# A change to a kernel

A Trainium2 kernel in raw Bass. Each change is traced through the code before it is run; then its result is given, and at the end why.

## The inputs

From the reference program:

~~~python
D_MODEL = 1024
BATCH = 1
SEQ = 128
DEPTH = 2
DEC_BATCH = 1
DEC_SEQ = 256
PAST_LEN = 128
GRID_W = 64
HEAD_DIM = 64
N_Q_HEADS = 8
N_KV_HEADS = 2
Q_PER_KV = N_Q_HEADS // N_KV_HEADS
Q_W = N_Q_HEADS * HEAD_DIM
KV_W = N_KV_HEADS * HEAD_DIM
CONV_CH = D_MODEL // 2
CONV_K = 31
CONV_PAD = CONV_K // 2
MIX_WIDTH = Q_W + CONV_CH
IN_COLS = Q_W + 2 * KV_W + 2 * CONV_CH
AXIS_PAIRS = HEAD_DIM // 4
ROPE_THETA = 10000.0
Q_BLOCK = 128
N_EXPERTS = 16
N_GROUPS = 4
EXPERTS_PER_GROUP = N_EXPERTS // N_GROUPS
TOP_K = 2
D_FF_EXPERT = 512
EPS = 1e-6
kernel_name = 'hybrid_diffusion_attn_conformer_moe_step'
_drawn_inputs = setup_inputs
def setup_inputs(seed: int = 0) -> dict:
    key = jax.random.key(seed)
    ks = jax.random.split(key, 24)
    f32 = jnp.float32
    nrm = lambda k, shape, s: jax.random.normal(k, shape, f32) * s
    return {
        'x_prompt': nrm(ks[0], (BATCH, SEQ, D_MODEL), 1.0),
        'x_sample': nrm(ks[1], (DEC_BATCH, DEC_SEQ, D_MODEL), 1.0),
        'cache_k': nrm(ks[2], (DEC_BATCH, DEPTH, PAST_LEN, N_KV_HEADS, HEAD_DIM), 1.0),
        'cache_v': nrm(ks[3], (DEC_BATCH, DEPTH, PAST_LEN, N_KV_HEADS, HEAD_DIM), 1.0),
        'c': nrm(ks[4], (DEC_BATCH, D_MODEL), 1.0),
        'c_ctx': nrm(ks[5], (D_MODEL,), 1.0),
        'w_mod': nrm(ks[6], (DEPTH, D_MODEL, 6 * D_MODEL), 0.5 * D_MODEL ** -0.5),
        'b_mod': nrm(ks[7], (DEPTH, 6 * D_MODEL), 0.02),
        'norm1_g': 1.0 + nrm(ks[8], (DEPTH, D_MODEL), 0.02),
        'norm2_g': 1.0 + nrm(ks[9], (DEPTH, D_MODEL), 0.02),
        'w_in': nrm(ks[10], (DEPTH, D_MODEL, IN_COLS), D_MODEL ** -0.5),
        'q_norm_g': 1.0 + nrm(ks[11], (DEPTH, HEAD_DIM), 0.02),
        'k_norm_g': 1.0 + nrm(ks[12], (DEPTH, HEAD_DIM), 0.02),
        'conv_dw_w': nrm(ks[13], (DEPTH, CONV_K, CONV_CH), CONV_K ** -0.5),
        'conv_dw_b': nrm(ks[14], (DEPTH, CONV_CH), 0.02),
        'conv_ln_g': 1.0 + nrm(ks[15], (DEPTH, CONV_CH), 0.02),
        'conv_ln_b': nrm(ks[16], (DEPTH, CONV_CH), 0.02),
        'w_out': nrm(ks[17], (DEPTH, MIX_WIDTH, D_MODEL), MIX_WIDTH ** -0.5),
        'w_router': nrm(ks[18], (D_MODEL, N_EXPERTS), D_MODEL ** -0.5),
        'b_router': nrm(ks[19], (N_EXPERTS,), 0.01),
        'w_gate': nrm(ks[20], (DEPTH, N_EXPERTS, D_MODEL, D_FF_EXPERT), D_MODEL ** -0.5),
        'w_up': nrm(ks[21], (DEPTH, N_EXPERTS, D_MODEL, D_FF_EXPERT), D_MODEL ** -0.5),
        'w_down': nrm(ks[22], (DEPTH, N_EXPERTS, D_FF_EXPERT, D_MODEL), D_FF_EXPERT ** -0.5),
    }
def setup_inputs(seed=0):
    import zlib
    import numpy as np
    out = dict(_drawn_inputs(seed))
    spreads = {}
    factors = {'norm1_g': 2.955,
     'q_norm_g': 8.0,
     'k_norm_g': 3.035,
     'conv_dw_b': 3.196,
     'conv_ln_g': 6.242,
     'conv_ln_b': 5.532,
     'cache_k': 8.0,
     'cache_v': 8.0}
    for name, (base, spread) in spreads.items():
        noise = np.random.default_rng([zlib.crc32(name.encode()), seed]).standard_normal(out[name].shape)
        drawn = base * np.exp(spread * noise) if base else spread * noise
        out[name] = __import__('jax').numpy.asarray(drawn.astype(out[name].dtype))
    for name, factor in factors.items():
        out[name] = (out[name] * factor).astype(out[name].dtype)
    return out
~~~

## The kernel

This version passes the check below. Parts that the changes do not touch are left out, as marked.

~~~python
from contextlib import ExitStack
import concourse.bass as bass
from concourse import mybir
ALU = mybir.AluOpType
ACT = mybir.ActivationFunctionType
AX = mybir.AxisListType
F32 = mybir.dt.float32
I32 = mybir.dt.int32
U32 = mybir.dt.uint32
P = 128
D = 1024
KD = D // P
LAYERS = 2
TILES = 3
HEADS, KV_HEADS, HD = 8, 2, 64
PAIRS = HEADS // KV_HEADS
QW, KVW = HEADS * HD, KV_HEADS * HD
CH = 512
CM = CH // P
TAPS = 31
PAD = TAPS // 2
CONV_W = 3 * P + 4 * PAD
CONV_OFF = [0, P + 2 * PAD, 2 * P + 2 * PAD]
E = 16
GROUPS = 4
EPG = E // GROUPS
FF = 512
KF = FF // P
# ... lines 29 to 34 stand in the diff
_n = MOD1
for _l in range(LAYERS):
    MOD_A.append(0 if _l == 0 else MOD_G[_l - 1] + MODC - MOD2)
    MOD_N.append(_n)
    IN_AT.append(MOD_N[_l] + MODN - MOD1)
    MOD_B.append(IN_AT[_l] + 4)
    OUT_AT.append(MOD_B[_l] + MOD2 - MODN)
    MOD_G.append(OUT_AT[_l] + 2)
    EXP_AT.append(MOD_G[_l] + MODC - MOD2 + (MOD1 if _l + 1 < LAYERS else 0))
# ... lines 44 to 47 left out
V_CHUNK = [0, 2, 3]
LOGITS = [4, 7, 4]
BACK = [4, 3, 7]
# ... lines 51 to 56 left out
XT, GATE, UP, HT, YB = 0, 2, 3, 4, 5
class Steps:
    def __init__(self, eng, sem):
        self.eng, self.sem, self.n = eng, sem, 0
    def link(self, ins):
        self.mark(ins)
        self.eng.wait_ge(self.sem, self.n)
# ... lines 64 to 68 left out
def slot_of(n):
    return n % SLOTS
def uses(n):
    return n // SLOTS + 1
def mod_item(l, c):
    if c < MOD1:
        return MOD_A[l] + c
    if c < MODN:
        return MOD_N[l] + c - MOD1
    return MOD_B[l] + c - MODN if c < MOD2 else MOD_G[l] + c - MOD2
def mod_bank(l, c):
    if c < MOD1:
        return c if l == 0 else (7, 3, 2, 7)[c]
    return (4, 7, 0, 1, 0, 0, 3, 2)[c - MOD1]
HEAD_FILL = [(8 + hd // 4, hd % 4 * (KD // 4), (hd % 4 + 1) * (KD // 4)) for hd in range(HEADS)]
# ... lines 84 to 91 left out
def build(nc, x_prompt, x_sample, cache_k, cache_v, c, c_ctx, w_mod, b_mod, norm1_g, norm2_g, w_in, q_norm_g,
          k_norm_g, conv_dw_w, conv_dw_b, conv_ln_g, conv_ln_b, w_out, w_router, b_router, w_gate, w_up, w_down,
          table, y_prompt, y_sample, new_k, new_v):
    mod_dram = nc.dram_tensor("mod_rows", (2, 6 * D), F32, kind="Internal").ap()
    h2_dram = nc.dram_tensor("h2_rows", (CAP, D), F32, kind="Internal").ap()
    slot_dram = nc.dram_tensor("slot_tokens", (E * CAP, 1), F32, kind="Internal").ap()
    y_dram = nc.dram_tensor("expert_rows", (E * CAP, D), F32, kind="Internal").ap()
    with ExitStack() as ctx:
        ctx.enter_context(nc.allow_non_contiguous_dma(reason="small parameter rows"))
        def sb(name, shape, dt=F32):
            return ctx.enter_context(nc.sbuf_tensor(name, shape, dt))
        def sem(name):
            return ctx.enter_context(nc.semaphore(name))
        ps = ctx.enter_context(nc.psum_tensor("ps", [P, 8, 512], F32))
        ring = sb("ring", [P, SLOTS, KD * SEG])
        x = sb("x", [P, TILES, D])
        shiftB = sb("shiftB", [P, 2, D])
        scaleB = sb("scaleB", [P, 2, D])
        gateB = sb("gateB", [P, 2, D])
        h = sb("h", [P, TILES, D])
        hT = sb("hT", [P, TILES, KD, P])
        table_sb = sb("table_sb", [P, table.shape[1]])
        wr = sb("wr", [P, KD, E])
        br = sb("br", [P, E])
        cc = sb("cc", [P, 2, KD])
        cs = sb("cs", [P, 2, KD])
        qkg = sb("qkg", [P, 2, HD])
        lnB = sb("lnB", [P, 2, CH])
        convw = sb("convw", [P, CM, TAPS + 1])
        stat = sb("stat", [P, 64])
        half_neg = sb("half_neg", [P, 16])
        slot_rows_sb = sb("slot_rows_sb", [E * TILES, P])
        route = sb("route", [P, TILES, E])
        gates = sb("gates", [P, TILES, 2])
# ... lines 126 to 132 stand in the diff
            nonlocal o
            o += n
            return scr[:, o - n:o]
        qk = cut(TILES * 640).rearrange("p (t n) -> p t n", t=TILES)
        tmp = cut(2 * 640).rearrange("p (t n) -> p t n", t=2)
# ... lines 138 to 141 left out
        assert o >= 5120 + (MOD1 + 2) * SEG
        qk_sq = scr[:, TILES * 640 + 2 * 640:2 * TILES * 640 + 2 * 640].rearrange("p (t n) -> p t n", t=TILES)
        vall = cut(4 * KVW).rearrange("p (c n) -> p c n", c=4)
        ck = cut(KVW)
        sg = cut(CH)
        assert o <= 9712
# ... lines 148 to 156 stand in the diff
        hid = cut(FF)
        hidT = cut(FF)
        ybuf = cut(D)
        ov_a = cut(D)
        ov_b = cut(D)
# ... lines 162 to 170 left out
        ident, tri, ones = col(P), col(P), col(P)
# ... lines 172 to 177 left out
        rowB_in = sem("rowB_in"); gain_in = sem("gain_in"); small_in = sem("small_in")
        modA_st = sem("modA_st"); modB_st = sem("modB_st"); modG_st = sem("modG_st"); rowC_in = sem("rowC_in")
        modC_st = sem("modC_st"); rowG_in = sem("rowG_in"); rowA_in = sem("rowA_in")
# ... lines 181 to 189 left out
        first_bc_ps = sem("first_bc_ps")
# ... lines 191 to 195 left out
        cs_ready = sem("cs_ready"); first_shift = sem("first_shift"); mod_taken = sem("mod_taken")
        mod_done = sem("mod_done"); ln_norm = sem("ln_norm")
# ... lines 198 to 218 left out
        w_mod_v = w_mod.rearrange("l (p k) n -> l p k n", k=KD)
        w_in_v = w_in.rearrange("l (p k) n -> l p k n", k=KD)
        w_out_v = w_out.rearrange("l (k p) n -> l p k n", k=KD)
        w_gate_v = w_gate.rearrange("l e (p k) n -> l e p k n", k=KD)
        w_up_v = w_up.rearrange("l e (p k) n -> l e p k n", k=KD)
# ... lines 224 to 226 left out
        def slot_w(s, n=SEG):
            return ring[:, s, 0:KD * n].rearrange("p (k n) -> p k n", k=KD)
# ... lines 229 to 234 left out
        def _(sp):
            def load(n, src, size=SEG):
                if past(n // SLOTS):
                    sp.wait_ge(slot_used[slot_of(n)], n // SLOTS)
                sp.dma_start(slot_w(slot_of(n), size), src).then_inc(slot_loaded[slot_of(n)], 16)
            def load_mod(l, c):
                load(mod_item(l, c), w_mod_v[l, :, :, c * SEG:(c + 1) * SEG])
            sp.dma_start(cc[:, 0, :], c_ctx.rearrange("(p k) -> p k", k=KD)).then_inc(c_in, 16)
            sp.dma_start(cc[:, 1, :], c[0].rearrange("(p k) -> p k", k=KD)).then_inc(c_in, 16)
            half = KD // 2
            sp.dma_start(slot_w(0)[:, 0:half, :], w_mod_v[0, :, 0:half, 0:SEG]).then_inc(first_half, 16)
            sp.dma_start(slot_w(0)[:, half:KD, :], w_mod_v[0, :, half:KD, 0:SEG]).then_inc(slot_loaded[0], 16)
            for c_ in range(1, MOD1):
                load_mod(0, c_)
            sp.dma_start(x[:, 0, :], x_prompt[0]).then_inc(x_in, 16)
            sp.dma_start(x[:, 1:3, :], x_sample[0].rearrange("(t p) n -> p t n", p=P)).then_inc(x_in, 16)
            for l in range(LAYERS):
                for c_ in range(MOD1, MODN):
                    load_mod(l, c_)
# ... lines 254 to 257 left out
                for c_ in range(MODN, MOD2):
                    load_mod(l, c_)
                for n in range(2):
                    load(OUT_AT[l] + n, w_out_v[l, :, :, n * SEG:(n + 1) * SEG])
                for c_ in range(MOD2, MODC):
                    load_mod(l, c_)
                if l + 1 < LAYERS:
                    for c_ in range(MOD1):
                        load_mod(l + 1, c_)
                with sp.Fori(0, E // 2) as i:
                    for j in range(2):
                        for m, w in enumerate((w_gate_v, w_up_v, w_down_v)):
                            n = EXP_AT[l] + 3 * j + m
                            s = slot_of(n)
                            sp.wait_ge(slot_used[s], i + n // SLOTS)
                            src = w[bass.ds(l, 1), bass.ds(i * 2 + j, 1)]
                            if m < 2:
                                sp.dma_start(slot_w(s), src.rearrange("l e p k n -> (l e p) k n"))\
                                    .then_inc(slot_loaded[s], 16)
                            else:
                                sp.dma_start(ring[:, s, 0:KF * D], src.rearrange("l e p n -> (l e p) n"))\
# ... lines 279 to 284 left out
        def overflow(eng, l, e, run, signals):
            at = (l * E + e) * 2
            n = eng.value_load(count[0:1, bass.ds(e, 1)], min_val=0, max_val=CAP)
            def skip(first, tiles):
                for s, by in signals:
                    if past(first):
                        eng.wait_ge(s, first * by)
                    eng.sem_inc(s, by * tiles)
            with eng.If(n > P):
                run(1, at)
                with eng.If(n > 2 * P):
                    run(2, at + 1)
                with eng.Else():
                    skip(at + 1, 1)
            with eng.Else():
                skip(at, 2)
        @block.gpsimd
        def _(pool):
# ... lines 303 to 312 left out
            def rstd(out, in_, n, scale, eps):
                step.link(g.tensor_scalar(out, in_, scale, eps, ALU.mult, ALU.add))
                return g.tensor_tensor(out, out, half_neg[:, 0:n], ALU.pow)
            def spread(dst, j, s):
                pool.dma_start(dst, mod_dram[:, j * D:(j + 1) * D].partition_broadcast(P)).then_inc(s, 16)
            def norm_rstd(which, l, t):
                pool.wait_ge(sumsq, l * 6 + which * 3 + t + 1)
# ... lines 320 to 331 stand in the diff
                if l:
# ... lines 333 to 340 stand in the diff
                if l == 0:
                    for n in range(4):
                        for t in range(1, TILES):
# ... lines 344 to 354 stand in the diff
                    step.link(g.tensor_scalar(stats(QKR + HEADS, 2), stats(QKSS + HEADS, 2), 1.0 / HD, EPS,
                                              ALU.mult, ALU.add))
                    g.tensor_tensor(stats(QKR, 10), stats(QKR, 10), half_neg[:, 0:10], ALU.pow).then_inc(qk_rstd, 1)
                    if t == 0:
                        pool.wait_ge(rope_ready, l * 3 + 1)
                        pool.wait_ge(proj_taken, l * 9 + taken(3, 0))
                        pool.dma_start(new_k[:, l].rearrange("b s h d -> (b s) (h d)"),
                                       qk[:, 0, QW:QW + KVW]).then_inc(cache_st, 16)
# ... lines 363 to 372 stand in the diff
                    pool.wait_ge(ln_norm, l * 3 + t + 1)
                    step.link(g.tensor_tensor(z, z, lnB[:, 0, :], ALU.mult))
                    g.tensor_tensor(z, z, lnB[:, 1, :], ALU.add).then_inc(ln_out, 1)
                def ln_silu(t):
                    pool.wait_ge(ln_sig, l * 3 + t + 1)
                    g.tensor_tensor(h[:, t, CH:D], h[:, t, CH:D], sg, ALU.mult).then_inc(mix_ready, 1)
                for t in range(TILES):
                    pool.wait_ge(ln_var, l * 3 + t + 1)
                    rstd(stats(LNR, 1), stats(LNV + 1, 1), 1, 1.0, EPS).then_inc(ln_rstd, 1)
                    ln_affine(t)
# ... lines 383 to 395 stand in the diff
                                            out_offset=bass.IndirectOffsetOnAxis(ap=pick[:, n:n + 1], axis=0),
                                            in_=tok_id[:, n // 2:n // 2 + 1], in_offset=None).then_inc(scatter_st, 16)
                pool.wait_ge(scatter_st, (l + 1) * (2 * TILES * 16))
                pool.dma_start(slot_rows_sb[:, :], slot_rows).then_inc(slots_in, 16)
                pool.wait_ge(slots_ready, l + 1)
                def gather(e):
                    pool.indirect_dma_start(out=xs[:, e % 2, :], out_offset=None, in_=h2_dram,
                                            in_offset=bass.IndirectOffsetOnAxis(
                                                ap=slot_tok[:, e * TILES:e * TILES + 1], axis=0))\
                        .then_inc(gathered[e % 2], 16)
                pool.wait_ge(h2_st, (l + 1) * (TILES * 16))
# ... lines 407 to 414 stand in the diff
                for e in range(E):
                    def run(t, at):
                        if past(at):
                            pool.wait_ge(ov_hT, at)
                        pool.indirect_dma_start(out=ov_a, out_offset=None, in_=h2_dram,
# ... lines 420 to 436 left out
        def proj_wait(eng, l, c, t):
            if t < 2:
                eng.wait_ge(proj_ps, l * 8 + [p for p in PROJ if p[1] < 2].index((c, t)) + 1)
            else:
                eng.wait_ge(slot_used[slot_of(IN_AT[l] + c)], uses(IN_AT[l] + c))
        def outp_wait(eng, l, n, t):
            if t < 2:
                eng.wait_ge(outp_ps, l * 4 + 2 * t + n + 1)
            else:
                eng.wait_ge(slot_used[slot_of(OUT_AT[l] + n)], uses(OUT_AT[l] + n))
        @block.scalar
# ... lines 448 to 455 stand in the diff
                act.dma_start(ck, cache_k[:, l].rearrange("b s h d -> (b s) (h d)")).then_inc(small_in, 16)
                act.dma_start(qkg[:, 0, :], q_norm_g[l:l + 1, :].broadcast_to([P, HD])).then_inc(small_in, 16)
                act.dma_start(qkg[:, 1, :], k_norm_g[l:l + 1, :].broadcast_to([P, HD])).then_inc(small_in, 16)
                act.dma_start(lnB[:, 0, :], conv_ln_g[l:l + 1, :].broadcast_to([P, CH])).then_inc(small_in, 16)
                act.dma_start(lnB[:, 1, :], conv_ln_b[l:l + 1, :].broadcast_to([P, CH])).then_inc(small_in, 16)
            act.dma_start(table_sb[:, :], table).then_inc(table_in, 16)
            act.wait_ge(c_in, 32)
            a.activation(cs[:, :, :], cc[:, :, :], ACT.Sigmoid).then_inc(c_sig, 1)
            act.dma_start(wr[:, :, :], w_router.rearrange("(p k) e -> p k e", k=KD)).then_inc(router_in, 16)
# ... lines 465 to 470 left out
            for l in range(LAYERS):
                def square_sum(t):
                    a.activation(h[:, t, :], x[:, t, :], ACT.Square, accum_out=stats(SS1 + t)).then_inc(sumsq, 1)
                def take_hT(which, t):
                    for n in range(2 * t, 2 * t + 2):
                        act.wait_ge(hT_ps, l * 18 + which * 6 + n + 1)
                        a.copy(hT[:, n // 2, 4 * (n % 2):4 * (n % 2) + 4, :].rearrange("p k n -> p (k n)"),
# ... lines 478 to 485 left out
                if l == 0:
                    for n in range(4):
                        act.wait_ge(first_bc_ps, n + 1)
                        a.copy(scaleB[:, n // 2, n % 2 * SEG:(n % 2 + 1) * SEG], ps[:, 4 + (n + 1) % 4, :]).then_inc(first_scale, 1)
                for t in range(TILES):
                    take_hT(0, t)
                def take_mixT(t, half):
                    n = 3 * half + t
                    act.wait_ge(hT_ps, l * 18 + 6 + n + 1)
                    a.copy(hT[:, t, 4 * half:4 * half + 4, :].rearrange("p k n -> p (k n)"), ps[:, n % 4, :])\
# ... lines 496 to 554 left out
                for t in range(TILES):
# ... lines 556 to 558 left out
                    a.activation(sg, h[:, t, CH:D], ACT.Sigmoid).then_inc(ln_sig, 1)
# ... lines 560 to 572 left out
                def take_y(k, i, j):
# ... lines 574 to 576 left out
                    a.copy(ybuf[:, 0:SEG], ps[:, YB, :])
                    act.wait_ge(slot_used[slot_of(EXP_AT[l] + 3 * j + 2)], i + uses(EXP_AT[l] + 3 * j + 2))
                    a.copy(ybuf[:, SEG:D], ps[:, YB + 1, :]).then_inc(y_taken, 1)
# ... lines 580 to 603 left out
                    expert(i, 1, False)
                take_y(E - 1, E // 2 - 1, 1)
            for t in range(TILES):
                scale_pick(LAYERS - 1, t)
        @block.vector
        def _(dve):
# ... lines 610 to 636 stand in the diff
                    if c % 2:
                        ins.then_inc(mod_done, 1)
            def combine(l, t):
                dve.wait_ge(bcG_in, l * 32 + 32)
                a0, a1 = pick_buf[t]
                dve.wait_ge(picked[t], (l + 1) * 32)
                dve.wait_ge(scaled, l * TILES + t + 1)
                step.link(v.scalar_tensor_tensor(a0, a1, gates[:, t, 1:2], a0, ALU.mult, ALU.add))
                step.link(v.tensor_tensor(a0, a0, gateB[:, group(t), :], ALU.mult))
                v.tensor_tensor(x[:, t, :], x[:, t, :], a0, ALU.add).then_inc(combined, 1)
            for c_ in range(MOD1 + 1):
                mod_take(0, c_)
            for n in range(4):
                dve.wait_ge(first_bc_ps, 4 + n + 1)
                v.tensor_copy(shiftB[:, n // 2, n % 2 * SEG:(n % 2 + 1) * SEG], ps[:, n, :]).then_inc(first_shift, 1)
# ... lines 652 to 655 left out
            for l in range(LAYERS):
                def norm(which, t):
# ... lines 658 to 660 left out
                    step.link(v.scalar_tensor_tensor(h[:, t, :], x[:, t, :], stats(R1 + t), scaleB[:, group(t), :],
                                                     ALU.mult, ALU.mult))
                    v.tensor_tensor(h[:, t, :], h[:, t, :], shiftB[:, group(t), :], ALU.add).then_inc(h_ready, 1)
                if l:
                    mod_take(l, MOD1)
                    mod_take(l, MOD1 + 1)
# ... lines 667 to 673 left out
                if l == 0:
                    mod_take(l, MOD1 + 1)
                def conv_input(t):
                    proj_wait(dve, l, 1, t)
                    dve.wait_ge(proj_taken, l * 9 + taken(0, t))
                    v.tensor_tensor(h[:, t, 0:CH], ps[:, proj_bank(1, t), :], h[:, t, 0:CH], ALU.mult)\
                        .then_inc(z_ready, 1)
                def tap(part_, k, first=False):
                    o0, n = (CONV_OFF[0], P) if part_ == 0 else (CONV_OFF[1], 2 * P)
                    for m in range(CM):
# ... lines 684 to 686 left out
                        if first:
                            v.tensor_scalar(out, span, w, convw[:, m, TAPS:TAPS + 1], ALU.mult, ALU.add)\
                                .then_inc(conv_step[part_], 1)
                        else:
                            dve.wait_ge(conv_step[part_], (l * TAPS + k - 1) * CM + m + 1)
                            v.scalar_tensor_tensor(out, span, w, out, ALU.mult, ALU.add).then_inc(conv_step[part_], 1)
# ... lines 693 to 707 left out
                def table_b(ap, n):
                    return ap.unsqueeze(1).broadcast_to([P, n, HD])
                def rope(t):
# ... lines 711 to 714 left out
                    v.tensor_reduce(stats(QKSS, 10), heads(qk_sq[:, t, :]), AX.X, ALU.add).then_inc(qk_ss, 1)
                    tap(1, ROPE_AT[t])
                    dve.wait_ge(qk_rstd, l * 3 + t + 1)
                    step.link(v.tensor_tensor(heads(qk[:, t, :]), heads(qk[:, t, :]),
                                              stats(QKR, 10).unsqueeze(2).broadcast_to([P, 10, HD]), ALU.mult))
# ... lines 720 to 724 left out
                    if t == 0:
                        qg = qkg[:, 0, :].unsqueeze(1).broadcast_to([P, PAIRS, HD])
                        for gg in range(KV_HEADS):
                            v.tensor_tensor(q_out[:, gg], grouped(q)[:, gg], qg, ALU.mult)
                        v.tensor_tensor(heads(kk), heads(kk), table_b(qkg[:, 1, :], 2), ALU.mult).then_inc(rope_ready, 1)
                        return
                    step.mark(v.tensor_tensor(heads(q), heads(q), table_b(qkg[:, 0, :], HEADS), ALU.mult))
                    step.link(v.tensor_tensor(heads(kk), heads(kk), table_b(qkg[:, 1, :], 2), ALU.mult))
                    step.mark(v.tensor_tensor(heads(tmp[:, 0, :]), heads(qk[:, t, :]), table_b(ropeC[:, t - 1, :], 10),
                                              ALU.mult))
                    def axes(ap, half):
                        return ap.rearrange("p (h a s f) -> p h a s f", a=2, s=2, f=16)[:, :, :, half, :]
                    for half in range(2):
                        sin = ropeS[:, t - 1, :].rearrange("p (a s f) -> p a s f", a=2, s=2)[:, :, half, :]
                        ins = v.tensor_tensor(axes(tmp[:, 1, :], half), axes(qk[:, t, :], 1 - half),
                                              sin.unsqueeze(1).broadcast_to([P, 10, 2, 16]), ALU.mult)
                        (step.link if half else step.mark)(ins)
                    for gg in range(KV_HEADS):
                        v.tensor_tensor(q_out[:, gg], grouped(tmp[:, 0, 0:QW])[:, gg], grouped(tmp[:, 1, 0:QW])[:, gg],
                                        ALU.add)
                    v.tensor_tensor(kk, tmp[:, 0, QW:QW + KVW], tmp[:, 1, QW:QW + KVW], ALU.add).then_inc(rope_ready, 1)
# ... lines 746 to 758 left out
                def head_output(hd):
# ... lines 760 to 762 left out
                    v.tensor_tensor(h[:, :, hd * HD:(hd + 1) * HD],
                                    ps[:, 7, 0:TILES * HD].rearrange("p (t d) -> p t d", d=HD),
                                    stats(RI, TILES).unsqueeze(2).broadcast_to([P, TILES, HD]), ALU.mult)\
# ... lines 766 to 770 left out
                def ln_normalize(t):
                    dve.wait_ge(ln_rstd, l * 3 + t + 1)
                    v.tensor_scalar(h[:, t, CH:D], ps[:, BACK[t], :], stats(LNV), stats(LNR), ALU.subtract, ALU.mult)\
                        .then_inc(ln_norm, 1)
                score_max(0)
                for hd in range(HEADS):
# ... lines 777 to 783 left out
                    if HEAD_FILL[hd][2] == KD:
# ... lines 785 to 795 left out
                for t in range(TILES):
                    for n in range(2):
                        u = 2 * t + n
                        outp_wait(dve, l, n, t)
                        cols = slice(n * SEG, (n + 1) * SEG)
                        if u >= 2:
                            dve.wait_ge(resid, l * 6 + u - 1)
                        step.link(v.tensor_tensor(part[:, u % 2, :], ps[:, out_bank(t, n), :], gateB[:, group(t), cols],
                                                  ALU.mult))
                        v.tensor_tensor(x[:, t, cols], x[:, t, cols], part[:, u % 2, :], ALU.add).then_inc(resid, 1)
# ... lines 806 to 819 left out
                def beats(out_gt, out_eq, scores, n, m):
                    sv = scores.rearrange("p (n m) -> p n m", m=m)
                    mine = sv.unsqueeze(3).broadcast_to([P, n, m, m])
                    other = sv.unsqueeze(2).broadcast_to([P, n, m, m])
                    ov = [a_[:, 0:n * m * m].rearrange("p (n i j) -> p n i j", i=m, j=m) for a_ in (out_gt, out_eq)]
                    before = tie.rearrange("p (i j) -> p i j", i=m).unsqueeze(1).broadcast_to([P, n, m, m])
                    step.mark(v.tensor_tensor(ov[0], other, mine, ALU.is_gt))
                    step.link(v.tensor_tensor(ov[1], other, mine, ALU.is_equal))
                    step.link(v.tensor_tensor(ov[1], ov[1], before, ALU.mult))
                    step.link(v.tensor_tensor(out_gt[:, 0:n * m * m], out_gt[:, 0:n * m * m], out_eq[:, 0:n * m * m],
                                              ALU.add))
                    return out_gt[:, 0:n * m * m].rearrange("p (n j) -> p n j", j=m)
                dve.wait_ge(score_ready, l * 3 + 3)
                step.link(v.tensor_tensor(by_tile(sb_), route[:, :, :], br[:, :].unsqueeze(1).broadcast_to([P, TILES, E]),
                                          ALU.add))
                step.link(v.tensor_reduce(rank, beats(gt, eq, sb_, NG, EPG), AX.X, ALU.add))
                step.link(v.tensor_scalar(top, rank, 2.0, None, ALU.is_lt))
                step.link(v.tensor_tensor(pm, top, sb_, ALU.mult))
                step.link(v.tensor_reduce(gs, pm.rearrange("p (n m) -> p n m", m=EPG), AX.X, ALU.add))
                step.link(v.tensor_reduce(grank, beats(gt, eq, gs, TILES, GROUPS), AX.X, ALU.add))
                step.link(v.tensor_scalar(gsel, grank, 1.0, None, ALU.is_lt))
                v.tensor_tensor(sel.rearrange("p (n m) -> p n m", m=EPG), top.rearrange("p (n m) -> p n m", m=EPG),
                                gsel.unsqueeze(2).broadcast_to([P, NG, EPG]), ALU.mult).then_inc(sel_ready, 1)
                dve.wait_ge(pos_ps, l + 1)
                step.link(v.tensor_tensor(by_tile(pm), by_tile(ps[:, 5, 0:NE]),
                                          slot_base.unsqueeze(1).broadcast_to([P, TILES, E]), ALU.add))
                step.link(v.tensor_tensor(pm, pm, sel, ALU.mult))
                step.mark(v.tensor_reduce(pmax, by_tile(pm), AX.X, ALU.max))
                step.link(v.tensor_reduce(psum, by_tile(pm), AX.X, ALU.add))
# ... lines 849 to 854 left out
                step.mark(v.tensor_tensor(by_tile(hi), by_tile(pm), pmax.unsqueeze(2).broadcast_to([P, TILES, E]),
                                          ALU.is_equal))
                step.link(v.tensor_tensor(sw, s_flat, sel, ALU.mult))
                step.link(v.tensor_reduce(wsum, by_tile(sw), AX.X, ALU.add))
                step.mark(v.reciprocal(wr_, wsum))
                step.link(v.tensor_tensor(lo, sel, hi, ALU.subtract))
                step.mark(v.tensor_tensor(lo, lo, sw, ALU.mult))
                step.link(v.tensor_tensor(hi, hi, sw, ALU.mult))
                step.mark(v.tensor_reduce(psum, by_tile(lo), AX.X, ALU.add))
                step.link(v.tensor_reduce(pmax, by_tile(hi), AX.X, ALU.add))
                step.mark(v.tensor_tensor(gates[:, :, 0], psum, wr_, ALU.mult))
                step.link(v.tensor_tensor(gates[:, :, 1], pmax, wr_, ALU.mult))
# ... lines 867 to 871 left out
                if l + 1 < LAYERS:
                    for c_ in range(1, MOD1):
                        mod_take(l + 1, c_)
# ... lines 875 to 882 left out
                def expert(i, j, last):
                    e = i * 2 + j
                    dve.wait_ge(sig_ready, l * E + e + 1)
                    v.tensor_tensor(hid, ps[:, GATE, :], hid, ALU.mult).then_inc(silu_ready, 1)
                    dve.wait_ge(silu_ready, l * E + e + 1)
                    dve.wait_ge(up_ps, l * E + e + 1)
                    v.tensor_tensor(hid, ps[:, UP, :], hid, ALU.mult).then_inc(hid_ready, 1)
                    def run(t, at):
# ... lines 891 to 897 left out
                        v.tensor_tensor(ov_a[:, 0:FF], ps[:, GATE, :], ov_a[:, 0:FF], ALU.mult).then_inc(ov_silu, 1)
                        dve.wait_ge(ov_silu, at + 1)
                        dve.wait_ge(ov_up, at + 1)
                        v.tensor_tensor(ov_a[:, 0:FF], ps[:, UP, :], ov_a[:, 0:FF], ALU.mult).then_inc(ov_hid, 1)
# ... lines 902 to 919 left out
        def _(pe):
            pe.wait_ge(cs_ready, 1)
            def accumulate(out, stationary, moving, n):
                for k in range(n):
                    mm = pe.matmul(out, stationary(k), moving(k), start=(k == 0), stop=(k == n - 1))
                return mm
            def loaded(n):
                pe.wait_ge(slot_loaded[slot_of(n)], uses(n) * 16)
            def modulation(l, c, k0=0, k1=KD):
                n = mod_item(l, c)
                if k1 <= KD // 2 and n == 0:
                    pe.wait_ge(first_half, 16)
# ... lines 932 to 939 stand in the diff
            modulation(0, 0, KD // 2, KD)
            for c_ in range(1, MOD1):
                modulation(0, c_)
            modulation(0, MOD1)
            pe.wait_ge(table_in, 16)
            pe.wait_ge(mod_done, 1)
            for first, banks in ((2, (5, 6, 7, mod_bank(0, MOD1))), (0, (0, 1, 2, 3))):
                for n in range(4):
# ... lines 948 to 955 stand in the diff
            for l in range(LAYERS):
                if l:
                    modulation(l, MOD1)
                    modulation(l, MOD1 + 1)
                    pe.wait_ge(y_taken, l * E)
                def transposed(which, t):
                    for n in range(2 * t, 2 * t + 2):
                        if n >= 4:
                            pe.wait_ge(hT_ready, l * 18 + which * 6 + n - 3)
                        for m in range(4):
                            k = 4 * (n % 2) + m
                            mm = pe.transpose(ps[:, n % 4, m * P:(m + 1) * P], h[:, t, k::KD], ident)
                        mm.then_inc(hT_ps, 1)
                def hT_wait(which, t):
                    pe.wait_ge(hT_ready, l * 18 + which * 6 + 2 * t + 2)
                for t in range(TILES):
                    pe.wait_ge(h_ready, l * 6 + t + 1)
                    transposed(0, t)
                    if l == 0 and t == 0:
                        modulation(l, MOD1 + 1, KD // 2, KD)
                def project(c, t, n=SEG):
                    i = PROJ.index((c, t))
                    s = slot_of(IN_AT[l] + c)
                    hT_wait(0, t)
                    loaded(IN_AT[l] + c)
                    if proj_bank(c, t) == 7 and i < 4:
                        pe.wait_ge(mod_taken, l * MODC + MODN)
# ... lines 983 to 988 left out
                    mm = accumulate(ps[:, proj_bank(c, t), 0:n], lambda k: hT[:, t, k, :],
                                    lambda k: slot_w(s, n)[:, k, :], KD)
                    mm.then_inc(*((proj_ps, 1) if t < 2 else (slot_used[s], 1)))
                def z_transposed(t):
                    pe.wait_ge(z_ready, l * 3 + t + 1)
                    for m in range(CM):
                        mm = pe.transpose(ps[:, t, m * P:(m + 1) * P], h[:, t, m * P:(m + 1) * P], ident)
                    mm.then_inc(zT_ps, 1)
                for i_, (c_, t_) in enumerate(PROJ):
                    project(c_, t_, 2 * KVW if c_ == 3 else SEG)
                    if i_ == 2:
                        hT_wait(0, 2)
                        pe.wait_ge(small_in, (l + 1) * 128)
                        for m in range(CM):
                            mm = pe.transpose(ps[:, 3, m * (TAPS + 1):(m + 1) * (TAPS + 1)], sg[0:TAPS + 1, m * P:(m + 1) * P],
                                              ident[0:TAPS + 1, 0:TAPS + 1])
                        mm.then_inc(convw_ps, 1)
# ... lines 1006 to 1010 left out
                modulation(l, MODN, 0, KD // 2)
                pe.wait_ge(proj_taken, l * 9 + 9)
                pe.transpose(ps[:, 7, P:2 * P], ck, ident)
                for t in range(TILES):
                    pe.wait_ge(rope_ready, l * 3 + t + 1)
                    for j in range(PAIRS):
                        mm = pe.transpose(ps[:, 4 + t, j * P:(j + 1) * P], h[:, t, j * P:(j + 1) * P], ident)
                    mm.then_inc(qkT_ps, 1)
                    mm = pe.transpose(ps[:, 7, V_CHUNK[t] * P:(V_CHUNK[t] + 1) * P], qk[:, t, QW:QW + KVW], ident)
                    if t == 2:
                        mm.then_inc(qkT_ps, 1)
                    c, k0 = ((MODN, KD // 2), (MODN + 1, 0), (MODN + 1, KD // 2))[t]
                    modulation(l, c, k0, k0 + KD // 2)
# ... lines 1024 to 1028 left out
                def conv_back(t):
# ... lines 1030 to 1034 left out
                    for m in range(CM):
                        mm = pe.transpose(ps[:, BACK[t], m * P:(m + 1) * P], acc[:, m, t * P:(t + 1) * P], ident)
                    mm.then_inc(back_ps, 1)
# ... lines 1038 to 1040 left out
                for hd in range(HEADS):
                    u = l * (HEADS * TILES) + hd * TILES
                    for t in range(TILES):
                        pe.wait_ge(exp_done, u + t + 1)
                        if hd == 0 and t == 0:
                            pe.wait_ge(mod_taken, l * MODC + 2 * MOD1)
                        for n in range(len(KEY_CHUNKS[t])):
                            mm = pe.transpose(ps[:, 1 + t, n * P:(n + 1) * P], prob[:, t, n * P:(n + 1) * P], ident)
                        mm.then_inc(t_ps, 1)
# ... lines 1050 to 1052 left out
                    if k0 == 0 and c > 8:
                        pe.wait_ge(mod_taken, l * MODC + c)
# ... lines 1055 to 1057 left out
                    for t in range(TILES):
# ... lines 1059 to 1061 left out
                        mm = accumulate(ps[:, 7, t * HD:(t + 1) * HD], lambda n: probT[:, t, n * P:(n + 1) * P],
                                   lambda n: vall[:, ks[n], g_ * HD:(g_ + 1) * HD], len(ks))
                    mm.then_inc(o_ps, 1)
                for t in range(TILES):
                    conv_back(t)
                def mix_transposed(t, half):
                    n = 3 * half + t
                    if half:
                        pe.wait_ge(mix_ready, l * 3 + t + 1)
                    if n == 0:
                        pe.wait_ge(mod_taken, l * MODC + MOD2)
# ... lines 1073 to 1076 left out
                    for m in range(4):
                        k = 4 * half + m
                        mm = pe.transpose(ps[:, n % 4, m * P:(m + 1) * P], h[:, t, k * P:(k + 1) * P], ident)
                    mm.then_inc(hT_ps, 1)
                def project_out(t, n, half):
                    u = 2 * t + n
                    s = slot_of(OUT_AT[l] + n)
                    pe.wait_ge(hT_ready, l * 18 + 6 + 3 * half + t + 1)
                    if half == 0:
# ... lines 1086 to 1090 left out
                    for k in range(4 * half, 4 * half + 4):
                        mm = pe.matmul(ps[:, out_bank(t, n), :], hT[:, t, k, :], slot_w(s)[:, k, :],
                                       start=(k == 0), stop=(k == KD - 1))
                    if half:
                        mm.then_inc(*((outp_ps, 1) if t < 2 else (slot_used[s], 1)))
# ... lines 1096 to 1098 left out
                def router(t):
# ... lines 1100 to 1104 left out
                    accumulate(ps[:, LOGITS[t], 0:E], lambda k: hT[:, t, k, :], lambda k: wr[:, k, :], KD)\
# ... lines 1106 to 1129 left out
                modulation(l, MOD2, 0, KD // 2)
# ... lines 1131 to 1136 left out
                modulation(l, MOD2, KD // 2, KD)
# ... lines 1138 to 1140 left out
                else:
                    modulation(l, MOD2 + 1, 0, KD // 2)
                pe.wait_ge(slots_in, (l + 1) * 16)
                pe.transpose(ps[:, 6, 0:E * TILES], slot_rows_sb[:, :], ident[0:E * TILES, 0:E * TILES]).then_inc(slots_ps, 1)
                if l + 1 < LAYERS:
                    for c_ in range(1, MOD1):
                        pe.wait_ge(mod_taken, (l + 1) * MODC - 2 + c_)
                        modulation(l + 1, c_)
                else:
                    modulation(l, MOD2 + 1, KD // 2, KD)
                pe.wait_ge(pos_ready, l + 1)
                def expert_slot(j, m):
                    return slot_of(EXP_AT[l] + 3 * j + m)
                def expert_loaded(i, j, m):
                    pe.wait_ge(slot_loaded[expert_slot(j, m)], (i + uses(EXP_AT[l] + 3 * j + m)) * 16)
                def token_transposes(rows, s):
                    for n in range(2):
                        for m in range(4):
                            mm = pe.transpose(ps[:, XT + n, m * P:(m + 1) * P], rows[:, 4 * n + m::KD], ident)
                        mm.then_inc(s, 1)
# ... lines 1161 to 1163 left out
                def gate_up(bank, s, src):
                    return accumulate(ps[:, bank, :], lambda k: src[:, k * P:(k + 1) * P],
                                      lambda k: slot_w(s)[:, k, :], KD)
                def hidden_transposes(rows):
                    for k in range(KF):
                        mm = pe.transpose(ps[:, HT, k * P:(k + 1) * P], rows[:, k:FF:KF], ident)
                    return mm
                def down(s, src, n):
                    w = ring[:, s, 0:KF * D].rearrange("p (k n) -> p k n", k=KF)
                    return accumulate(ps[:, YB + n, :], lambda k: src[:, k * P:(k + 1) * P],
                                      lambda k: w[:, k, n * SEG:(n + 1) * SEG], KF)
# ... lines 1175 to 1224 left out
                pe.wait_ge(mod_taken, (l + 1) * MODC + (MOD1 if l + 1 < LAYERS else 0))
# ... lines 1226 to 1234 left out
_INS = ['x_prompt', 'x_sample', 'cache_k', 'cache_v', 'c', 'c_ctx', 'w_mod', 'b_mod', 'norm1_g', 'norm2_g', 'w_in',
# ... lines 1236 to 1253 left out
def kernel(**inputs):
# ... lines 1255 to 1259 left out
    for name in _INS + ['table']:
        a = _table() if name == 'table' else _np.ascontiguousarray(inputs[name])
        arrays[f"in_{name}_dram"] = a
        args.append(nc.dram_tensor(f"in_{name}_dram", a.shape, mybir.dt.from_np(a.dtype), kind="ExternalInput").ap())
    for i, shape in enumerate(_OUTS):
        args.append(nc.dram_tensor(f"out_{i}_dram", shape, F32, kind="ExternalOutput").ap())
# ... lines 1266 to 1268 left out
~~~

## The check

Each version is built for the chip and then run in the instruction-level simulator with its race detector on. The run must end, and the outputs must be finite and agree with the reference within bounds. A version can fail by a data race, a semaphore race, a deadlock, NaN or inf, wrong values, a read of memory that it has not written, or a refusal by the build. The simulator fills memory that was never written with NaN and refuses most reads of bytes that still belong to an earlier tile. The race detector takes semaphore waits and drains, with what follows from them, as order. Queue order serves between TensorE's matmuls and transposes, except in the row-tile case below; on another engine it does not order a compute instruction's write after an earlier compute instruction's read, whatever the distance. It also counts as data races, when nothing orders them, two engines on one PSUM bank and 32-partition quadrant, reads included; two matmuls from different row tiles of one tiling mode into one bank and quadrant; and two Pool instructions in which different Q7 cores both read or both write the same 16 partitions, the cores being counted from each operand's start partition. A wait on an engine's compute instruction covers its earlier compute instructions. Most reads of SBUF or PSUM bytes last written under another tensor's name are refused, padding included.

## Change 1, to the kernel above

~~~diff
--- before.py
+++ after.py
@@ -29,6 +29,9 @@
 CAP = TILES * P
 SEG = 512
 MODC = 6 * D // SEG
+LANES = 2
+LW = SEG // LANES
+LP = P // LANES
 SLOTS = 6
 MOD1, MODN, MOD2 = 4, 6, 10
 MOD_A, MOD_N, IN_AT, MOD_B, OUT_AT, MOD_G, EXP_AT = [], [], [], [], [], [], []
@@ -126,7 +129,8 @@
         pick = sb("pick", [P, TILES * 2], U32)
         slot_tok = sb("slot_tok", [P, 48], U32)
         count = sb("count", [1, E], I32)
-        rowC = sb("rowC", [2, D])
+        cs_rep = sb("cs_rep", [P, KD, LP])
+        rowC = sb("rowC", [P, 2 * LW])
         scr = sb("scr", [P, 9712])
         o = 0
         def cut(n):
@@ -148,9 +152,18 @@
         prob = scr[:, 0:TILES * 384].rearrange("p (t n) -> p t n", t=TILES)
         probT = scr[:, TILES * 384:2 * TILES * 384].rearrange("p (t n) -> p t n", t=TILES)
         part = qk[:, 0:2, 0:SEG]
-        rowA, gainA = scr[0:2, 5120:5120 + MOD1 * SEG], scr[0:2, 5120 + MOD1 * SEG:5120 + (MOD1 + 2) * SEG]
-        rowB, rowS, rowG = scaleB[0:2, 0], shiftB[0:2, 0], scaleB[0:2, 0]
-        gainB = hT[0:2, 0].rearrange("p k n -> p (k n)")
+        rowA, gainA = scr[:, 5120:5120 + MOD1 * LW], scr[:, 5120 + MOD1 * LW:5120 + (MOD1 + 2) * LW]
+        rowB, rowS, rowG = scaleB[:, 0, 0:2 * LW], shiftB[:, 0, 0:2 * LW], scaleB[:, 0, 0:2 * LW]
+        gainB = hT[:, 0].rearrange("p k n -> p (k n)")[:, 0:2 * LW]
+        def lane_in(eng, rows, vec, done):
+            for b in range(LANES):
+                eng.dma_start(rows[b * LP:(b + 1) * LP, :].rearrange("p (c n) -> p c n", n=LW),
+                              vec.rearrange("o (c b n) -> o b c n", b=LANES, n=LW)[:, b].broadcast_to(
+                                  [LP, vec.shape[1] // SEG, LW])).then_inc(done, 16)
+        def lane_out(eng, vec, rows, done):
+            for b in range(LANES):
+                eng.dma_start(vec.rearrange("g (c b n) -> g b c n", b=LANES, n=LW)[:, b],
+                              rows[b * LP:b * LP + 2, :].rearrange("g (c n) -> g c n", n=LW)).then_inc(done, 16)
         o = 0
         xs = cut(2 * D).rearrange("p (b n) -> p b n", b=2)
         xsT = cut(D)
@@ -320,12 +333,12 @@
                 rstd(stats(R1 + t), stats(SS1 + t), 1, 1.0 / D, EPS).then_inc(rstd_ready, 1)
             def mod_a(l):
                 pool.wait_ge(mod_done, 2 * l + 1)
-                pool.dma_start(mod_dram[:, 0:MOD1 * SEG], rowA).then_inc(modA_st, 16)
-                pool.wait_ge(modA_st, l * 16)
+                lane_out(pool, mod_dram[:, 0:MOD1 * SEG], rowA, modA_st)
+                pool.wait_ge(modA_st, l * 32)
                 pool.wait_ge(h_ready, l * 6)
                 spread(scaleB[:, :, :], 1, bcA_in)
                 spread(shiftB[:, :, :], 0, bcA_in)
-            pool.dma_start(rowC[:, :], b_mod[0:1, 2 * D:3 * D].broadcast_to([2, D])).then_inc(rowC_in, 16)
+            lane_in(pool, rowC, b_mod[0:1, 2 * D:3 * D], rowC_in)
             for t in range(TILES):
                 norm_rstd(0, 0, t)
             for l in range(LAYERS):
@@ -333,8 +346,8 @@
                     for t in range(TILES):
                         norm_rstd(0, l, t)
                 pool.wait_ge(h_ready, l * 6 + 3)
-                pool.dma_start(rowB, b_mod[l:l + 1, 3 * D:4 * D].broadcast_to([2, D])).then_inc(rowB_in, 16)
-                pool.dma_start(rowS, b_mod[l:l + 1, 4 * D:5 * D].broadcast_to([2, D])).then_inc(rowB_in, 16)
+                lane_in(pool, rowB, b_mod[l:l + 1, 3 * D:4 * D], rowB_in)
+                lane_in(pool, rowS, b_mod[l:l + 1, 4 * D:5 * D], rowB_in)
                 g.memset(zT[:, :, 0:PAD], 0.0).then_inc(pads_set, 1)
                 g.memset(zT[:, :, PAD + P:PAD + P + 2 * PAD], 0.0).then_inc(pads_set, 1)
                 g.memset(zT[:, :, CONV_W - PAD:CONV_W], 0.0).then_inc(pads_set, 1)
@@ -344,11 +357,11 @@
                             pool.dma_start(y_dram.rearrange("(e t p) n -> p e t n", t=TILES, p=P)[:, 4 * n:4 * n + 4, t, :],
                                            x[:, 0, :].unsqueeze(1).broadcast_to([P, 4, D])).then_inc(filled_st, 16)
                 pool.wait_ge(mod_taken, l * MODC + MODN)
-                pool.dma_start(mod_dram[:, 2 * D:3 * D], rowC[:, :]).then_inc(modC_st, 16)
-                pool.wait_ge(modC_st, (l + 1) * 16)
+                lane_out(pool, mod_dram[:, 2 * D:3 * D], rowC, modC_st)
+                pool.wait_ge(modC_st, (l + 1) * 32)
                 spread(gateB[:, :, :], 2, bcG_in)
                 if l + 1 < LAYERS:
-                    pool.dma_start(rowC[:, :], b_mod[l + 1:l + 2, 2 * D:3 * D].broadcast_to([2, D])).then_inc(rowC_in, 16)
+                    lane_in(pool, rowC, b_mod[l + 1:l + 2, 2 * D:3 * D], rowC_in)
                 for t in range(TILES):
                     pool.wait_ge(qk_ss, l * 3 + t + 1)
                     step.link(g.tensor_scalar(stats(QKR, HEADS), stats(QKSS, HEADS), 1.0, HD * EPS, ALU.mult, ALU.add))
@@ -363,10 +376,10 @@
                         pool.dma_start(new_v[:, l].rearrange("b s h d -> (b s) (h d)"),
                                        vall[:, 0, :]).then_inc(cache_st, 16)
                 pool.wait_ge(slot_used[slot_of(IN_AT[l] + 3)], uses(IN_AT[l] + 3))
-                pool.dma_start(gainB, norm2_g[l:l + 1, :].broadcast_to([2, D])).then_inc(gain_in, 16)
+                lane_in(pool, gainB, norm2_g[l:l + 1, :], gain_in)
                 pool.wait_ge(mod_done, 2 * l + 2)
-                pool.dma_start(mod_dram[:, 3 * D:4 * D], rowB).then_inc(modB_st, 16)
-                pool.dma_start(mod_dram[:, 4 * D:5 * D], rowS).then_inc(modB_st, 16)
+                lane_out(pool, mod_dram[:, 3 * D:4 * D], rowB, modB_st)
+                lane_out(pool, mod_dram[:, 4 * D:5 * D], rowS, modB_st)
                 pool.wait_ge(cache_st, l * 32 + 32)
                 def ln_affine(t):
                     z = h[:, t, CH:D]
@@ -383,13 +396,13 @@
                     if t:
                         ln_silu(t - 1)
                 ln_silu(2)
-                pool.wait_ge(modB_st, l * 32 + 32)
+                pool.wait_ge(modB_st, l * 64 + 64)
                 spread(scaleB[:, :, :], 4, bcA_in)
                 spread(shiftB[:, :, :], 3, bcA_in)
                 for t in range(TILES):
                     norm_rstd(1, l, t)
                 pool.wait_ge(h_ready, l * 6 + 6)
-                pool.dma_start(rowG, b_mod[l:l + 1, 5 * D:6 * D].broadcast_to([2, D])).then_inc(rowG_in, 16)
+                lane_in(pool, rowG, b_mod[l:l + 1, 5 * D:6 * D], rowG_in)
                 pool.wait_ge(pos_ready, l + 1)
                 for n in range(TILES * 2):
                     pool.indirect_dma_start(out=slot_dram,
@@ -407,8 +420,8 @@
                 gather(0)
                 gather(1)
                 pool.wait_ge(mod_taken, (l + 1) * MODC)
-                pool.dma_start(mod_dram[:, 5 * D:6 * D], rowG).then_inc(modG_st, 16)
-                pool.wait_ge(modG_st, (l + 1) * 16)
+                lane_out(pool, mod_dram[:, 5 * D:6 * D], rowG, modG_st)
+                pool.wait_ge(modG_st, (l + 1) * 32)
                 spread(gateB[:, :, :], 5, bcG_in)
                 if l + 1 < LAYERS:
                     mod_a(l + 1)
@@ -448,8 +461,8 @@
         def _(act):
             a = nc.scalar
             def small_loads(l):
-                act.dma_start(rowA, b_mod[l:l + 1, 0:MOD1 * SEG].broadcast_to([2, MOD1 * SEG])).then_inc(rowA_in, 16)
-                act.dma_start(gainA, norm1_g[l:l + 1, :].broadcast_to([2, D])).then_inc(rowA_in, 16)
+                lane_in(act, rowA, b_mod[l:l + 1, 0:MOD1 * SEG], rowA_in)
+                lane_in(act, gainA, norm1_g[l:l + 1, :], rowA_in)
                 act.dma_start(sg[0:TAPS, :], conv_dw_w[l]).then_inc(small_in, 16)
                 act.dma_start(sg[TAPS:TAPS + 1, :], conv_dw_b[l:l + 1, :]).then_inc(small_in, 16)
                 act.dma_start(vall[:, 1, :], cache_v[:, l].rearrange("b s h d -> (b s) (h d)")).then_inc(small_in, 16)
@@ -610,27 +623,30 @@
             v = nc.vector
             step = Steps(dve, dve_step)
             dve.wait_ge(c_sig, 1)
-            v.tensor_tensor(cs[:, :, :], cs[:, :, :], cc[:, :, :], ALU.mult).then_inc(cs_ready, 1)
+            v.tensor_tensor(cs_rep[:, :, :].rearrange("p k (r g) -> p k r g", g=2),
+                            cs[:, :, :].rearrange("p g k -> p k g").unsqueeze(2).broadcast_to([P, KD, LP // 2, 2]),
+                            cc[:, :, :].rearrange("p g k -> p k g").unsqueeze(2).broadcast_to([P, KD, LP // 2, 2]),
+                            ALU.mult).then_inc(cs_ready, 1)
             def mod_take(l, c):
                 n = mod_item(l, c)
                 if c == 0:
-                    dve.wait_ge(rowA_in, (l + 1) * 32)
+                    dve.wait_ge(rowA_in, (l + 1) * 64)
                 if c == MOD1:
-                    dve.wait_ge(rowC_in, (l + 1) * 16)
+                    dve.wait_ge(rowC_in, (l + 1) * 32)
                 if c == MODN:
-                    dve.wait_ge(rowB_in, (l + 1) * 32)
+                    dve.wait_ge(rowB_in, (l + 1) * 64)
                 if c == MOD2:
-                    dve.wait_ge(rowG_in, (l + 1) * 16)
-                half = slice(c % 2 * SEG, (c % 2 + 1) * SEG)
+                    dve.wait_ge(rowG_in, (l + 1) * 32)
+                half = slice(c % 2 * LW, (c % 2 + 1) * LW)
                 if c < MOD1:
-                    row = rowA[:, c * SEG:(c + 1) * SEG]
+                    row = rowA[:, c * LW:(c + 1) * LW]
                 else:
                     row = (rowC, rowB, rowS, rowG)[(c - MOD1) // 2][:, half]
                 dve.wait_ge(slot_used[slot_of(n)], uses(n))
-                v.tensor_tensor(row, ps[0:2, mod_bank(l, c), :], row, ALU.add).then_inc(mod_taken, 1)
+                v.tensor_tensor(row, ps[:, mod_bank(l, c), 0:LW], row, ALU.add).then_inc(mod_taken, 1)
                 if c // 2 in (1, 4):
                     if c == 8:
-                        dve.wait_ge(gain_in, (l + 1) * 16)
+                        dve.wait_ge(gain_in, (l + 1) * 32)
                     dve.wait_ge(mod_taken, l * MODC + c + 1)
                     gain = (gainA if c < MOD1 else gainB)[:, half]
                     ins = v.scalar_tensor_tensor(row, row, 1.0, gain, ALU.add, ALU.mult)
@@ -932,8 +948,10 @@
                 elif k0 == 0 or n == 0:
                     loaded(n)
                 for k in range(k0, k1):
-                    mm = pe.matmul(ps[0:2, mod_bank(l, c), :], cs[:, :, k], slot_w(slot_of(n))[:, k, :],
-                                   start=(k == 0), stop=(k == KD - 1))
+                    for b in range(LANES):
+                        mm = pe.matmul(ps[b * LP:(b + 1) * LP, mod_bank(l, c), 0:LW], cs_rep[:, k, :],
+                                       slot_w(slot_of(n))[:, k, b * LW:(b + 1) * LW],
+                                       start=(k == 0), stop=(k == KD - 1))
                 if k1 == KD:
                     mm.then_inc(slot_used[slot_of(n)], 1)
             modulation(0, 0, 0, KD // 2)
@@ -948,8 +966,11 @@
                     if banks[n] == mod_bank(0, MOD1):
                         pe.wait_ge(mod_taken, MOD1 + 1)
                     c_ = first + n % 2
-                    pe.matmul(ps[:, banks[n], :], ident[0:2, n // 2:n // 2 + 1].broadcast_to([2, P]),
-                              rowA[:, c_ * SEG:(c_ + 1) * SEG], start=True, stop=True).then_inc(first_bc_ps, 1)
+                    for b in range(LANES):
+                        mm = pe.matmul(ps[:, banks[n], b * LW:(b + 1) * LW],
+                                       ident[b * LP:b * LP + 2, b * LP + n // 2:b * LP + n // 2 + 1].broadcast_to([2, P]),
+                                       rowA[b * LP:b * LP + 2, c_ * LW:(c_ + 1) * LW], start=True, stop=True)
+                    mm.then_inc(first_bc_ps, 1)
             pe.wait_ge(first_scale, 3)
             modulation(0, MOD1 + 1, 0, KD // 2)
             pe.wait_ge(router_in, 32)
~~~

### Trace

1. Hunks in order.
- Constants: `LANES=2`, `LW=256`, `LP=64`.
- New `cs_rep` [128,8,64]; `rowC` becomes [128,512].
- `rowA`, `gainA`, `rowB/S/G`, `gainB` become 128-partition views; helpers `lane_in` and `lane_out` issue two DMAs each, +16 apiece.
- `mod_a`: `lane_out` of `rowA`, `modA_st` wait `l*32`; first `rowC` load through `lane_in`.
- `rowB`, `rowS` loads on `rowB_in`.
- `rowC` store, `modC_st` wait `(l+1)*32`; next `rowC` load.
- `gainB` load; `rowB`, `rowS` stores on `modB_st`.
- `modB_st` wait `l*64+64`; `rowG` load.
- `rowG` store, `modG_st` wait `(l+1)*32`.
- ACT: `rowA`, `gainA` loads on `rowA_in`.
- DVE: product into `cs_rep`; `mod_take` waits doubled; reads `ps[:, bank, 0:LW]`.
- PE `modulation`: two matmuls per k, on partitions 0-63 and 64-127.
- PE first broadcast: two matmuls per bank, operands at partitions 0-1 and 64-65, output on all 128 partitions.

2. Semaphore counts: does each wait equal the full sum?
- `rowA_in`: two `lane_in` calls, 4 DMAs, 64 per layer. Waits are 64 and 128.
- `rowC_in`: 32 per load. Waits are 32 and 64. The second load follows `pool.wait_ge(modC_st, 32)`, which follows `mod_taken >= 6`, so DVE's wait at 32 has passed.
- `rowB_in`: 64 per layer, wait `(l+1)*64`.
- `rowG_in` and `gain_in`: 32 per layer, wait `(l+1)*32`.
- `modA_st`: `mod_a` is called only with l=1; 32 arrive, wait 32.
- `modC_st` and `modG_st`: 32 per layer. `modB_st`: two `lane_out` calls, 64 per layer, waits 64 and 128.
- `first_bc_ps`: one increment per n, on the b=1 matmul, 8 in total as before. The Trainium skill, "TensorE: Matmul & The Clock Gate", states that matmuls end in program order, so the b=1 increment covers b=0.
All printed waits match. Further waits on these semaphores could sit in left-out lines and are not assessed.

3. Space and views. `cs_rep` adds 8×64×4 = 2048 bytes per partition. `rowC` falls from 4096 to 2048 bytes. The net change is zero. `rowA` spans `scr` columns 5120..6143 and `gainA` 6144..6655, inside the earlier column span 5120..8191, but now on all partitions. Is another user of those columns on partitions 2-127 live? The `cut` views there cover all 128 partitions, so any full-tile access already met partitions 0-1 under the old ordering. `rowB` is loaded after `h_ready >= l*6+3`, `gainB` after `slot_used` of projection item 3, and `rowG` after `h_ready >= l*6+6`. Those waits retire the readers of `scaleB`, `shiftB` and `hT[:,0]` on every partition.

4. `lane_in` and `lane_out` layout. For `rowA`, vec has 2048 columns, c=4, b=2, n=256. Lane b, chunk c holds columns c×512+b×256 onward, on 64 partitions. For c=3, b=1 that is columns 1792..2047. `lane_out` reads partitions b×64 and b×64+1 as g=0 and g=1 and writes `mod_dram[g, c*512+b*256...]`. The two lanes together fill each row of `mod_dram`, and the mapping inverts the load.

5. `cs_rep`. Output view [128,8,32,2]; element (p,k,2r+g) = `cs[p,g,k]*cc[p,g,k]`. `cs` is written by ACT under `c_sig`, and `cc` by DMA under `c_in`, which ACT waited on. Both inputs start at partition 0. PE reads `cs_rep` after `pe.wait_ge(cs_ready, 1)`, and the whole tensor is written. `cs` now keeps the bare sigmoid; no printed line reads it later.

6. `modulation`. Stationary `cs_rep[:, k, :]` is [128,64], moving is [128,256], output is 64 partitions × 256 columns. Output partition b×64+m carries group m%2 and columns b×256 onward, matching step 4. Do the two `start=True` matmuls at k=0 wipe each other's group? Lane 0 writes quadrants 0-1 and lane 1 writes quadrants 2-3. The Trainium skill, "PSUM — Partial Sum Buffer", says a first matmul clears written-bits only in the quadrants it writes, and that different column tiles may share a bank. Trip k=0: both overwrite. Trips k=1..7: both add. Both contract over partitions 0-127, so they share one row tile. The `slot_used` increment sits on k=7, b=1, after all sixteen.

7. Wider PSUM footprint. `modulation` and `mod_take` previously touched quadrant 0 of `mod_bank`; now they touch all four. The printed other users of those banks (projections, transposes, `ps[:, 4+(n+1)%4, :]`, `ps[:, n, :]`) address all 128 partitions, so they already needed ordering against quadrant 0, and the same waits cover the rest. Interleaved matmuls between the k-halves could not have started groups in that bank before either. `mod_take` reads columns 0..255 on 128 partitions, all written by the matmuls; `row` and `gain` are fully loaded by `lane_in`.

8. First broadcast, values. First pass, n=0: bank 5, `c_=2`. b=0: stationary `ident[0:2, 0:1]`, moving `rowA[0:2, 512:768]`, output `ps[:, 5, 0:256]`. b=1: stationary `ident[64:66, 64:65]`, moving `rowA[64:66, 512:768]`, output `ps[:, 5, 256:512]`. For n=2, bank 7: columns 1 and 65 select g=1. n=3 uses `mod_bank(0,4)` = 4 after `mod_taken >= 5`. The second `start=True` clears the bits of the bank but leaves columns 0..255 readable, and nothing accumulates afterwards. The values are right if the two writes are ordered.

9. First broadcast, ordering. Are the b=0 and b=1 matmuls ordered? Both have contraction size 2 and 128 output partitions, so they run in one tiling mode. The row tile follows the operands' start partition: 0 for b=0, 64 for b=1. These are different row tiles. Both write bank `banks[n]` in all four quadrants. Between them the loop `for b in range(LANES): mm = pe.matmul(...)` holds no wait, no drain and no increment on b=0; `mm.then_inc(first_bc_ps, 1)` follows only b=1. The PSUM page cited in step 6 states that different row tiles cannot use one bank at the same time, that disjoint columns do not help within a bank and quadrant, and that software must synchronize them. The check excludes queue order across row tiles and names this pair as a data race. It arises at n=0, bank 5, and again for banks 6, 7, 4, 0, 1, 2, 3.

10. Build legality. Start partitions 0 and 64 are legal tile positions for operands and output. Stationary and moving start on the same partition in each lane. The DMA patterns keep partitions in dim 0 and contiguous 1 KiB runs last. The DVE operands have three free dims. No printed operand breaks a stated rule.

11. Weighing. Counts, layouts, space and accumulation bits close in steps 2 to 8. The one fault found is the pair in step 9, unconditional, in the prologue before any layer work, and present on every schedule. The forecast is a data race: two matmuls from row tiles 0 and 64 writing PSUM bank 5 in the same quadrants with nothing ordering them.

Verdict before the run: it fails with a data race (chance of passing: 6 in 100).

### Result

The version failed with a data race.

~~~text
PsumBankConflict: PSUM bank conflict (core 0): PE WRITE(ps) and the earlier PE WRITE(ps) both use PSUM bank 5, partitions 0-31, and nothing orders them: the earlier instruction is PE instruction #81 and engine PE is only synchronized with PE instructions through #64. PSUM collision: two Tensor Engine matmuls from different row tiles (stationary operands at SBUF partitions 0 and 64, tiling mode 32x128) write the same PSUM bank quadrant (partitions 0-127 and 0-127) without ordering. The PE array runs different row tiles of one tiling mode concurrently; on trn2 this is NRT error 1004 (PSUM_COLLISION) at 4 or more fp32 columns per matmul and silently wrong sums at 1-2 columns.
Prior Instruction I-5674 :  PE Matmult wait:S[mod_done]>=1 out=[dt.float32@ps_set+2560:[[4096, 128], [1, 256]]] in=[dt.float32@scr_set+5632:[[9712, 2], [1, 256]], dt.float32@table_sb_set:[[675, 2], [0, 128]]] start_tensor_calc=True stop_tensor_calc=True tile_size=(32, 128) tile_position=(0, 0) 
Current Instruction I-5675 :  PE Matmult out=[dt.float32@ps_set+2816:[[4096, 128], [1, 256]]] in=[dt.float32@scr_set+627200:[[9712, 2], [1, 256]], dt.float32@table_sb_set+43264:[[675, 2], [0, 128]]] start_tensor_calc=True stop_tensor_calc=True tile_size=(32, 128) tile_position=(64, 0)  update:S[first_bc_ps]++1
~~~

## Trying a fix

Step 9 found it. Instruction #81, the b=0 matmul at tile position (0, 0), and the next one, b=1 at (64, 0), both write bank 5 in every quadrant, and PE is ordered only through #64. A repair has to put both contractions on one row tile, for all eight banks; `modulation` already does.

~~~diff
--- before.py
+++ after.py
@@ -969,6 +969,6 @@
                     for b in range(LANES):
                         mm = pe.matmul(ps[:, banks[n], b * LW:(b + 1) * LW],
-                                       ident[b * LP:b * LP + 2, b * LP + n // 2:b * LP + n // 2 + 1].broadcast_to([2, P]),
-                                       rowA[b * LP:b * LP + 2, c_ * LW:(c_ + 1) * LW], start=True, stop=True)
+                                       ident[:, b * LP + n // 2:b * LP + n // 2 + 1].broadcast_to([P, P]),
+                                       rowA[:, c_ * LW:(c_ + 1) * LW], start=True, stop=True)
                     mm.then_inc(first_bc_ps, 1)
             pe.wait_ge(first_scale, 3)
~~~

Both matmuls now contract over partitions 0-127, one row tile, so queue order serves. The identity column b*64 + n//2 is one only on that partition, so the same row is picked; the other 127 products are zero because `lane_in` and `mod_take` fill `rowA` everywhere with finite values. Counts and space stay as they were. The remaining risk is a fault that this early one hid, in the wider footprint of `rowA` or the mod banks; a pass is likely. Chance of passing: 86 in 100.

The patched version passed the check.

The pass confirms that the broadcast pair is ordered and that no second fault hid behind it in the check; the patched version was not run on a chip. The patch cures the fault: one shared row tile makes queue order serve, and the banks, columns and lanes stay. It gives up the two-partition contraction. A common row tile was not the only repair, as the try had it: a wait on the b=0 matmul before the b=1 matmul, or separate banks for the two, would also have removed the race. The code shows no other place to mend.

## Why change 1 failed

The rule is in the Trainium skill, "PSUM — Partial Sum Buffer": different row tiles must not write one bank and quadrant at the same time, even in disjoint columns, and software has to order them. Before the change one matmul per bank, always with operands from partitions 0-1, kept these lines safe. A chip would be harmed: the same page reports error 1004 at four or more fp32 columns, and these matmuls write 256 (chip not run).

The trace in hindsight. The forecast was right, and step 9, which decided it, holds. The trace named no second fault, and the patched version's run showed none.

Steps 2, 3 and 7 rested partly on left-out lines: further waits on the doubled semaphores, other users of the widened `scr` and `hT` views, and ordering around `mod_bank`. Step 5 rested on no left-out line reading `cs`. Step 10 covered printed operands only. The patched version alters only the two broadcast operands, so its simulator pass settles these doubts for the check, not for the chip.

To carry over. When a change splits a matmul into several with short contraction, read each one's operand start partition and output bank. Two from different row tiles of one tiling mode into one bank and quadrant need a wait or an explicit drain between them, separate banks or a common row tile, even with disjoint columns.
